# A change to a kernel

A Trainium2 kernel in Tile for eight cores. Each change is traced through the code before it is run; then its result is given, and at the end why.

## The inputs

From the reference program:

~~~python
D_MODEL = 1024
BATCH = 1
SEQ = 2048
DEPTH = 1
CTX_LEN = 256
GRID_W = 64
ROPE_THETA = 10000.0
Q_BLOCK = 128
LN_EPS = 1e-5
RMS_EPS = 1e-6
SUBLN_EPS = 1e-5
MLA_HEADS = 8
MLA_NOPE = 64
MLA_ROPE = 32
MLA_V = 64
MLA_Q_LORA = 384
MLA_KV_LORA = 256
MLA_WIDTH = MLA_HEADS * MLA_V
MLA_SCALE = (MLA_NOPE + MLA_ROPE) ** -0.5
DIFF_HEADS = 4
DIFF_HD = 64
DIFF_WIDTH = DIFF_HEADS * 2 * DIFF_HD
DIFF_SCALE = DIFF_HD ** -0.5
IN_SPLITS = (
    MLA_Q_LORA,
    MLA_KV_LORA,
    MLA_ROPE,
    MLA_WIDTH,
    DIFF_WIDTH,
    DIFF_WIDTH,
    DIFF_WIDTH,
    DIFF_WIDTH,
    2 * D_MODEL,
)
N_IN = sum(IN_SPLITS)
IN_OFFSETS = tuple(int(o) for o in np.cumsum(IN_SPLITS)[:-1])
ALPHA = (2 * DEPTH) ** 0.25
BETA = (8 * DEPTH) ** -0.25
kernel_name = "hybrid_mla_diffattn_dit_layer"
_drawn_inputs = setup_float32
def setup_float32(seed: int = 0) -> dict:
    key = jax.random.key(0)
    ks = jax.random.split(key, 20)
    nrm = lambda k, shape, s: jax.random.normal(k, shape, jnp.float32) * s
    L, D = DEPTH, D_MODEL
    return {
        "x": nrm(ks[0], (BATCH, SEQ, D), 1.0),
        "c": nrm(ks[1], (BATCH, D), 1.0),
        "ctx": nrm(ks[2], (BATCH, CTX_LEN, D), 1.0),
        "c_ctx": nrm(ks[3], (D,), 1.0),
        "w_mod": nrm(ks[4], (L, D, 3 * D), 0.5 * D ** -0.5),
        "b_mod": nrm(ks[5], (L, 3 * D), 0.01),
        "w_in": nrm(ks[6], (L, D, N_IN), D ** -0.5),
        "mla_q_norm": 1.0 + nrm(ks[7], (L, MLA_Q_LORA), 0.01),
        "mla_kv_norm": 1.0 + nrm(ks[8], (L, MLA_KV_LORA), 0.01),
        "w_uq": nrm(ks[9], (L, MLA_Q_LORA, MLA_HEADS * (MLA_NOPE + MLA_ROPE)), MLA_Q_LORA ** -0.5),
        "w_ukv": nrm(ks[10], (L, MLA_KV_LORA, MLA_HEADS * (MLA_NOPE + MLA_V)), MLA_KV_LORA ** -0.5),
        "diff_lambda": nrm(ks[11], (L, 4, DIFF_HD), 0.1),
        "diff_subln": 1.0 + nrm(ks[12], (L, 2 * DIFF_HD), 0.01),
        "w_oa": nrm(ks[13], (L, MLA_WIDTH, D), BETA * MLA_WIDTH ** -0.5),
        "w_ob": nrm(ks[14], (L, DIFF_WIDTH, D), BETA * DIFF_WIDTH ** -0.5),
        "w_out": nrm(ks[15], (L, D, D), BETA * D ** -0.5),
        "ln_g": 1.0 + nrm(ks[16], (L, D), 0.01),
        "ln_b": nrm(ks[17], (L, D), 0.01),
    }
def setup_float32(seed=0):
    import zlib
    import numpy as np
    out = dict(_drawn_inputs(seed))
    spreads = {}
    factors = {'ctx': 8.0,
     'c_ctx': 8.0,
     'b_mod': 8.0,
     'mla_q_norm': 8.0,
     'mla_kv_norm': 8.0,
     'w_uq': 8.0,
     'w_ukv': 6.794,
     'diff_lambda': 8.0,
     'diff_subln': 64.0,
     'w_oa': 6.748,
     'ln_g': 31.871,
     'ln_b': 32.84,
     'w_ob': 3.148}
    for name, (base, spread) in spreads.items():
        noise = np.random.default_rng([zlib.crc32(name.encode()), seed]).standard_normal(out[name].shape)
        drawn = base * np.exp(spread * noise) if base else spread * noise
        out[name] = __import__('jax').numpy.asarray(drawn.astype(out[name].dtype))
    for name, factor in factors.items():
        out[name] = (out[name] * factor).astype(out[name].dtype)
    return out
def setup_inputs():
    return {k: jnp.asarray(v).astype(jnp.bfloat16) for k, v in setup_float32(0).items()}
~~~

## The kernel

This version passes the check below. Parts that the changes do not touch are left out, as marked.

~~~python
import numpy as np
from contextlib import ExitStack
from concourse import mybir
import concourse.bass as bass
from concourse.kernels.custom_comms.mesh import tile_mesh_allgather_device, tile_mesh_alltoall_device
F32 = mybir.dt.float32
R32 = mybir.dt.float32r
BF = mybir.dt.bfloat16
ACT = mybir.ActivationFunctionType
ALU = mybir.AluOpType
AX = mybir.AxisListType
ALL = ("core_a", "core_b", "hbm")
GROUPS = [list(range(8))]
MLA_SCALE = 96.0 ** -0.5
DIFF_SCALE = 64.0 ** -0.5
ALPHA = 2.0 ** 0.25
def input_shard_spec():
    return {
        "x": (None, ALL, None),
        "w_mod": (None, None, ALL),
        "b_mod": (None, ALL),
    }
def _rope_rows(d_dim, half, tok):
    inv = 10000.0 ** (-np.arange(half, dtype=np.float64) / half)
    pos = [tok // 64, tok % 64]
    ang = np.zeros((d_dim, len(tok)))
    for d in range(d_dim):
        ang[d] = pos[d // (2 * half)] * inv[d % half]
    return np.cos(ang), np.sin(ang)
def _rope_perm(d_dim, half):
    p = np.zeros((d_dim, d_dim))
    for d in range(d_dim):
        if d % (2 * half) < half:
            p[d + half, d] = -1.0
        else:
            p[d - half, d] = 1.0
    return p
def kernel(tc, ins, outs):
# ... lines 39 to 43 left out
    for r in range(8):
# ... lines 45 to 47 left out
        td.append(np.tile(np.stack([cd, sd], 1)[:, :, None, :], (2, 1, 2, 1)))
        tq.append(np.tile(np.stack([cq_, sq_], 1), (4, 1, 1)))
# ... lines 50 to 57 left out
    E = mybir.EngineType
    with ExitStack() as st:
# ... lines 60 to 62 left out
        PE_ = tc.sbuf_pool(name="pe", bufs=1, side="right")
        pe = PE_.__enter__()
        WS = tc.sbuf_pool(name="wsm", bufs=3, side="right")
        wsm = WS.__enter__()
        PA = tc.sbuf_pool(name="pa", bufs=1, side="right")
        pa_ = PA.__enter__()
        psx = st.enter_context(tc.psum_pool(name="psx", bufs=1))
        PG = tc.psum_pool(name="psg0", bufs=7)
# ... lines 71 to 73 left out
        U = lambda f, *a: (lambda: f(*a))
        def gen(shape, dtype=F32, name="g"):
            return gen_pool[0].tile(shape, dtype, name=name, tag="g")
        def aux(shape, dtype=F32, name="x"):
            return psx.tile(shape, dtype, name=name, tag="x")
        def wtile(n, name="wg"):
            return wgp.tile([128, 8, n], BF, name=name, tag="wg")
        def stile(shape, name):
            return wsm.tile(shape, BF, name=name, tag="ws")
        def hold(t, src):
            nc.vector.tensor_copy(t, src)
        cin = per.tile([128, 2, 8], BF, name="cin")
        nc.sync.dma_start(out=cin[:, 0, :], in_=ins["c"][0].rearrange("(p k) -> p k", k=8))
        nc.sync.dma_start(out=cin[:, 1, :], in_=ins["c_ctx"].rearrange("(p k) -> p k", k=8))
        bm = per.tile([1, 384], BF, name="bm")
# ... lines 89 to 91 left out
        xo = per.tile([128, 2, 1024], BF, name="xo")
        nc.sync.dma_start(out=xo[:], in_=ins["x"][0].rearrange("(i p) d -> p i d", p=128))
        cstb = per.tile([128, 3, 128], BF, name="cstb")
        nc.sync.dma_start(out=cstb[:], in_=cst_d[:, :, :])
        idb, prd = cstb[:, 0, :], cstb[:, 1, :]
        co = pa_.tile([128, 2, 1024], BF, name="co")
        nc.sync.dma_start(out=co[:], in_=ins["ctx"][0].rearrange("(i p) d -> p i d", p=128))
        QTd = per.tile([128, 2176], BF, name="QTd")
        KTd = per.tile([128, 2304], BF, name="KTd")
        Vd = per.tile([128, 18, 129], BF, name="Vd")
        QT = per.tile([128, 2048], R32, name="QT")
        KT = per.tile([128, 2304], R32, name="KT")
        Vm = per.tile([128, 18, 65], BF, name="Vm")
        onf = pe.tile([128, 256], F32, name="onf")
        nc.gpsimd.memset(onf[:], 1.0)
        one4 = per.tile([1, 2, 2], BF, name="one4")
        nc.vector.memset(one4[:], 0.0)
        nc.vector.memset(one4[:, :, 0:1], 1.0)
        onesb = per.tile([128, 128], BF, name="onesb")
# ... lines 111 to 117 left out
        ones = pe.tile([128, 2], R32, name="ones")
        nc.vector.tensor_copy(ones[:], onf[:, 0:2])
        th = per.tile([128, 2, 8], F32, name="th")
        nc.scalar.activation(th[:], cin[:], ACT.Tanh, scale=0.5)
        s2 = per.tile([128, 2, 8], F32, name="s2")
        nc.vector.scalar_tensor_tensor(s2[:], th[:], 1.0, cin[:], op0=ALU.add, op1=ALU.mult)
        nc.vector.tensor_scalar(s2[:], s2[:], 0.5, None, op0=ALU.mult)
        sc = per.tile([128, 8, 2, 2], BF, name="sc")
# ... lines 126 to 132 left out
        for j in range(3):
            for k in range(8):
                nc.tensor.matmul(pm[:, j].rearrange("p v h -> p (v h)"), wm[:, k, j * 128:(j + 1) * 128], sc[:, k].rearrange("p v h -> p (v h)"), start=(k == 0), stop=False)
            nc.tensor.matmul(pm[:, j].rearrange("p v h -> p (v h)"), bm[0:1, j * 128:(j + 1) * 128], one4[:].rearrange("p v h -> p (v h)"), start=False, stop=True)
        m6 = per.tile([128, 3, 2], F32, name="m6")
        nc.vector.tensor_reduce(m6[:], pm[:], axis=AX.X, op=ALU.add)
        mod8 = per.tile([128, 8, 6], F32, name="mod8")
# ... lines 140 to 143 left out
        qnb = pe.tile([128, 5], BF, name="qnb")
        wc1 = stile([128, 8, 288], "wc1")
        wc2 = stile([128, 8, 384], "wc2")
        tabd = pe.tile([128, 2, 2, 256], BF, name="tabd")
        tabq = pe.tile([128, 2, 256], F32, name="tabq")
        wdk, wdq, wdv = wtile(512, "wdk"), wtile(512, "wdq"), wtile(512, "wdv")
        wukv = stile([128, 2, 8, 128], "wukv")
        wukvR = pe.tile([128, 2, 1024], R32, name="wukvR")
        wuqR = pe.tile([128, 3, 768], R32, name="wuqR")
        wcr = pe.tile([128, 2, 128], R32, name="wcr")
# ... lines 154 to 167 left out
        idf = per.tile([128, 128], F32, name="idf")
        nc.vector.tensor_copy(idf[:], idb)
        idr = per.tile([128, 128], R32, name="idr")
        nc.vector.tensor_copy(idr[:], idb)
        prq = pe.tile([128, 128], R32, name="prq")
        nc.vector.tensor_copy(prq[:], cstb[:, 2, :])
        xT = pa_.tile([128, 2, 8, 128], BF, name="xT")
        cT = pa_.tile([128, 2, 8, 128], BF, name="cT")
        pts_c = []
        for p in range(2):
            pt = gen([128, 8, 128], BF)
            for k in range(8):
                nc.tensor.transpose(pt[:, k, :], xo[:, p, k * 128:(k + 1) * 128], idb)
            nc.scalar.copy(xT[:, p], pt[:])
        for p in range(2):
            pt = gen([128, 8, 128], BF)
            for k in range(8):
                nc.tensor.transpose(pt[:, k, :], co[:, p, k * 128:(k + 1) * 128], idb)
            pts_c.append(pt)
        mod = per.tile([128, 24, 2], F32, name="mod")
        nc.vector.tensor_copy(mod[:].rearrange("p b v -> p (b v)"), mod8[:].rearrange("p r s -> p (r s)"))
        nc.vector.tensor_scalar(mod[:, 8:16, :], mod[:, 8:16, :], 1.0, None, op0=ALU.add)
        for p in range(2):
            nc.vector.tensor_copy(cT[:, p], pts_c[p][:])
        wcR = pa_.tile([128, 8, 672], R32, name="wcR")
        hr = pa_.tile([128, 8, 512], R32, name="hr")
        hball = per.tile([128, 8, 512], BF, name="hball")
        half = lambda t, k, o: t[:, k, o:o + 256].rearrange("p (a i) -> p a i", a=2)
        for k in range(8):
            nc.gpsimd.tensor_copy(wcR[:, k, 384:672], wc1[:, k, :])
            nc.vector.tensor_scalar(half(hr, k, 0), cT[:, :, k, :], mod[:, 8 + k, 1:2], mod[:, k, 1:2], op0=ALU.mult, op1=ALU.add)
            nc.scalar.activation(half(hr, k, 256), xT[:, :, k, :], ACT.Identity, scale=mod[:, 8 + k, 0:1], bias=mod[:, k, 0:1])
        for k in range(8):
            nc.vector.tensor_copy(wcR[:, k, 0:384], wc2[:, k, :])
        def warm(t, n):
            for i in range(n):
                nc.tensor.matmul(t[:], idb, xo[:, i % 2, 0:512], start=True, stop=True)
        warm(gen([128, 512]), 6)
        craw = pa_.tile([128, 2, 512], F32, name="craw")
        pkv = [gen([128, 512]) for _ in range(3)]
        for k in range(8):
            for t in range(3):
                lo = 384 + t * 128 if t < 2 else 544
                nc.tensor.matmul(pkv[t][:], wcR[:, k, lo:lo + 128], hr[:, k, :], start=(k == 0), stop=(k == 7))
        psr = gen([128, 4, 2])
        csqs = []
        for t in range(2):
            csq = wk.tile([128, 512], R32, name="csq", tag="w1")
            nc.scalar.activation(csq[:], pkv[t][:], ACT.Square)
            csqs.append(csq)
        nc.scalar.copy(KT[64:96, 0:256], pkv[2][96:128, 0:256])
        kraw = pa_.tile([128, 256], R32, name="kraw")
        nc.scalar.copy(kraw[:], pkv[2][:, 256:512])
        for k in range(8):
            nc.gpsimd.tensor_scalar(half(hball, k, 256), xT[:, :, k, :], mod[:, 8 + k, 0:1], mod[:, k, 0:1], op0=ALU.mult, op1=ALU.add)
        for t in range(2):
            nc.vector.tensor_copy(craw[:, t, :], pkv[t][:])
        qn = pe.tile([128, 5], F32, name="qn")
        nc.vector.tensor_copy(qn[:], qnb[:])
        cqR = pe.tile([128, 3, 256], R32, name="cqR")
        for i in range(4):
            for u in range(2):
                nc.tensor.matmul(psr[:, i, :], csqs[u][:, i * 128:(i + 1) * 128], ones[:], start=(u == 0), stop=(u == 1))
        prot = gen([128, 256])
        nc.tensor.matmul(prot[:], prq[:], kraw[:], start=True, stop=True)
        for k in range(8):
            nc.gpsimd.tensor_scalar(half(hball, k, 0), cT[:, :, k, :], mod[:, 8 + k, 1:2], mod[:, k, 1:2], op0=ALU.mult, op1=ALU.add)
        ka = pa_.tile([128, 256], F32, name="ka")
        kb = pa_.tile([128, 256], F32, name="kb")
        krs = pe.tile([128, 256], R32, name="krs")
        def rsqrt_steps(dst, src, n, eps, t):
            I32 = mybir.dt.int32
            v = nc.vector
            steps = []
            x = src
            if n is not None:
                x = t[1]
                steps.append(lambda: v.tensor_scalar(x, src, 1.0 / n, eps, op0=ALU.mult, op1=ALU.add))
            steps.append(lambda: v.tensor_scalar(dst.bitcast(I32), x.bitcast(I32), 1, None, op0=ALU.logical_shift_right))
            steps.append(lambda: v.tensor_scalar(dst.bitcast(I32), dst.bitcast(I32), -1, 0x5F3759DF, op0=ALU.mult, op1=ALU.add))
            for _ in range(3):
                steps.append(lambda: v.scalar_tensor_tensor(t[0], dst, -0.5, x, op0=ALU.mult, op1=ALU.mult))
                steps.append(lambda: v.tensor_tensor(t[0], t[0], dst, op=ALU.mult))
                steps.append(lambda: v.scalar_tensor_tensor(dst, t[0], 1.5, dst, op0=ALU.add, op1=ALU.mult))
            return steps
        def rsqrt(*a):
            for f in rsqrt_steps(*a):
                f()
        sK = pe.tile([64, 8, 256], BF, name="sK")
        sQ = pe.tile([64, 8, 256], BF, name="sQ")
        sV = pe.tile([128, 8, 2, 129], BF, name="sV")
        sMV = pe.tile([128, 8, 2, 65], BF, name="sMV")
        nc.gpsimd.memset(sV[:, :, :, 128:129], 1.0)
        nc.gpsimd.memset(sMV[:, :, :, 64:65], 2.0)
        def qk_mm(w, jj):
            pq_ = gen([128, 2, 256])
            for b in range(2):
                j = 2 * jj + b
                for k in range(8):
                    nc.tensor.matmul(pq_[:, b, :], w[:, k, j * 128:(j + 1) * 128], hball[:, k, 256:512], start=(k == 0), stop=(k == 7))
            qk = wk.tile([128, 2, 256], BF, name="qk", tag="w1")
            nc.scalar.copy(qk[:], pq_[:])
            return qk, jj
        def qk_rope(st_, dst, between=()):
            qk, jj = st_
            between = list(between) + [lambda: None] * 4
            pr = gen([128, 2, 256])
            nc.tensor.matmul(pr[:], prd, qk[:], start=True, stop=True)
            t1 = wk.tile([128, 2, 256], BF, name="t1", tag="w2")
            nc.vector.tensor_tensor(t1[:], qk[:], tabd[:, 0], op=ALU.mult)
            between[0]()
            t2 = wk.tile([128, 2, 256], BF, name="t2", tag="w3")
            nc.vector.tensor_tensor(t2[:], pr[:], tabd[:, 1], op=ALU.mult)
            between[1]()
            for o in range(2):
                nc.vector.tensor_tensor(dst[:, 4 * jj + o:4 * jj + o + 3:2, :], t1[64 * o:64 * o + 64], t2[64 * o:64 * o + 64], op=ALU.add)
                between[2 + o]()
        a0 = qk_mm(wdk, 0)
        rc6 = pe.tile([128, 3, 4], F32, name="rc6")
        nc.vector.tensor_scalar(rc6[:, 1], psr[:, :, 0], 1.0 / 256, 1e-6, op0=ALU.mult, op1=ALU.add)
        steps = rsqrt_steps(rc6[:, 2], rc6[:, 1], None, None, (rc6[:, 0],))
        a1 = qk_mm(wdk, 1)
        qk_rope(a0, sK, steps[0:4])
        b0 = qk_mm(wdq, 0)
        qk_rope(a1, sK, steps[4:8])
        b1 = qk_mm(wdq, 1)
        qk_rope(b0, sQ, steps[8:])
        dgs = []
        for i in range(4):
            dg = pa_.tile([128, 128], F32, name=f"dgr{i}")
            nc.vector.tensor_scalar(dg[:], idf[:], rc6[:, 2, i:i + 1], None, op0=ALU.mult)
            dgs.append(dg)
        def v_mm(t):
            pv = gen([128, 4, 128])
            for k in range(8):
                nc.tensor.matmul(pv[:].rearrange("p a b -> p (a b)"), hball[:, k, 256 + t * 128:384 + t * 128], wdv[:, k, :], start=(k == 0), stop=(k == 7))
            nc.scalar.copy(sV[:, 0::2, t, 0:128], pv[:])
            nc.scalar.copy(sV[:, 1::2, t, 0:128], pv[:])
        v_mm(0)
        qk_rope(b1, sQ)
        v_mm(1)
        for k in range(2):
            nc.gpsimd.tensor_copy(wukvR[:, k, 0:512].rearrange("p (h n) -> p h n", h=8), wukv[:, k, :, 0:64])
            nc.gpsimd.tensor_copy(wukvR[:, k, 512:1024].rearrange("p (h n) -> p h n", h=8), wukv[:, k, :, 64:128])
        for k in range(3):
            nc.gpsimd.tensor_copy(wuqR[:, k, 0:256].rearrange("p (h n) -> p h n", h=8), wuq[:, k, :, 64:96])
            nc.gpsimd.tensor_copy(wuqR[:, k, 256:768].rearrange("p (h n) -> p h n", h=8), wuq[:, k, :, 0:64])
        nc.scalar.copy(wcr[:], wukv[:, :, bass.ds(pid_act, 1), :].rearrange("p k o n -> p k (o n)"))
        pid_pe = nc.tensor.partition_id()
        pkc = gen([64, 256])
        for k in range(8):
            nc.tensor.matmul(pkc[:], wdk[:, k, bass.ds(pid_pe * 64, 64)], hball[:, k, 0:256], start=(k == 0), stop=(k == 7))
        nc.scalar.copy(KTd[0:64, 0:256], pkc[:])
        pv = gen([128, 2, 128])
        for i in range(2):
            for k in range(8):
                nc.tensor.matmul(pv[:, i, :], hball[:, k, i * 128:(i + 1) * 128], wdv[:, k, bass.ds((pid_pe // 2) * 128, 128)], start=(k == 0), stop=(k == 7))
        nc.scalar.copy(Vd[:, 0:2, 0:128], pv[:])
        def exchange(pairs):
            with tc.collective(replica_groups=GROUPS, shared_outs=[o for o, _ in pairs], sems=len(pairs)) as cc:
                for (o, i), sem in zip(pairs, cc.sems):
                    if len(i.shape) == 3:
                        cc.remote_dma_broadcast_einops(o, i, remote_sem=sem, rearrange="R p S f -> S p R f")
                    else:
                        cc.remote_dma_broadcast_einops(o, i, remote_sem=sem, repeat="R p f -> S p R f")
                for (o, _), sem in zip(pairs, cc.sems):
                    cc.wait_inc(sem, 16, acquire=[o])
        exchange([(KTd[0:64, 256:2304].rearrange("d (r i) -> d r i", r=8), sK[:]),
                  (QTd[0:64, 0:2048].rearrange("d (r i) -> d r i", r=8), sQ[:]),
                  (Vd[:, 2:18, :].rearrange("p (r t) d -> p r (t d)", r=8), sV[:].rearrange("p h t d -> p h (t d)"))])
        nc.vector.tensor_tensor(ka[96:128], kraw[96:128], tabq[96:128, 0, :], op=ALU.mult)
        nc.vector.tensor_tensor(kb[96:128], prot[96:128], tabq[96:128, 1, :], op=ALU.mult)
        nc.vector.tensor_tensor(krs[64:96], ka[96:128], kb[96:128], op=ALU.add)
        kax = per.tile([64, 1], F32, name="kax")
        kab = per.tile([64, 1], BF, name="kab")
        nc.vector.tensor_reduce(kax[:], KTd[0:64, 256:2304], axis=AX.X, op=ALU.max, apply_absolute_value=True)
        nc.vector.tensor_scalar(kab[:], kax[:], -1.01, None, op0=ALU.mult)
        def chunk(Q, rows, c):
            return Q[0:rows, 0:2048].rearrange("d (r p i) -> d p r i", r=8, p=2)[:, c // 2, 4 * (c % 2):4 * (c % 2) + 4, :]
        HD = dict(i=0, Q=QTd, K=KTd, mr=64, sr=128, V=Vd, dv=128, scale=DIFF_SCALE)
        HM = dict(i=1, Q=QT, K=KT, mr=96, sr=128, V=Vm, dv=64, scale=MLA_SCALE)
        nmax = per.tile([128, 2, 4, 4], R32, name="nmax")
        xmax = per.tile([128, 2, 5], F32, name="xmax")
        rcp = per.tile([128, 2, 1], F32, name="rcp")
        xmr = per.tile([128, 5], F32, name="xmr")
        nmr = per.tile([128, 4], F32, name="nmr")
        def max_piece(H, c, qt, g):
            nm, mx = nmax[:, H["i"], c], xmax[:, qt % 2]
            q0 = (4 * (c % 2) + qt) * 256 + (c // 2) * 128
            n = 512 if g < 4 else 256
            pm_ = gen([128, 512])
            nc.tensor.matmul(pm_[:, 0:n], H["Q"][0:H["mr"], q0:q0 + 128], H["K"][0:H["mr"], g * 512:g * 512 + n], start=True, stop=True)
            nc.vector.tensor_reduce(mx[:, g:g + 1], pm_[:, 0:n], axis=AX.X, op=ALU.max)
            if g == 4:
                nc.vector.tensor_reduce(nm[:, qt:qt + 1], mx, axis=AX.X, op=ALU.max, negate=True)
        def max_full(H, c):
            return [(0.26 if g < 4 else 0.13, U(max_piece, H, c, qt, g)) for qt in range(4) for g in range(5)] + [(0.3, U(max_end, H, c))]
        def max_bound(H, c):
            qa = wk.tile([64, 4, 128], BF, name="qa", tag="w2") if c == 0 else p2.tile([64, 4, 128], BF, name=f"qa{c}")
            fs["qa", c] = qa
            nc.scalar.activation(qa[:], chunk(H["Q"], 64, c), ACT.Abs)
        def max_bound2(H, c):
            qa, pb = fs["qa", c], gen([128, 4])
            for qt in range(4):
                nc.tensor.matmul(pb[:, qt:qt + 1], qa[:, qt, :], kab[:], start=True, stop=True)
            nm = nmax[:, H["i"], c]
            nc.vector.scalar_tensor_tensor(nm, pb[:], 60.0 / DIFF_SCALE, nm, op0=ALU.add, op1=ALU.min)
        def max_ctx(H, c, u):
            pm_ = gen([128, 2, 256])
            for i in range(2):
                q0 = (4 * (c % 2) + 2 * u + i) * 256 + (c // 2) * 128
                nc.tensor.matmul(pm_[:, i, :], H["Q"][0:H["mr"], q0:q0 + 128], H["K"][0:H["mr"], 0:256], start=True, stop=True)
            nc.vector.tensor_reduce(nmax[:, H["i"], c, 2 * u:2 * u + 2], pm_[:], axis=AX.X, op=ALU.max, negate=True)
        def max_end(H, c):
            nm = nmax[:, H["i"], c]
            ptm = gen([1, 4, 128])
            for qt in range(4):
                nc.tensor.matmul(ptm[:, qt, :], nm[:, qt:qt + 1], idr[:], start=True, stop=True)
            r = H["mr"]
            nc.scalar.copy(chunk(H["Q"], r + 1, c)[r:r + 1], ptm[:])
# ... lines 388 to 392 left out
        for i in range(4):
            nc.tensor.matmul(rkv[:, i * 128:(i + 1) * 128], onf[:, 0:128], dgs[i][:], start=True, stop=True)
        rkvs = wk.tile([128, 512], F32, name="rkvs", tag="w1")
        nc.scalar.copy(rkvs[:], rkv[:])
        csqq, pcs = [], []
        def cq_mm(t, k0, k1):
            if k0 == 0:
                pcs.append((aux if t == 2 else gen)([128, 256]))
            for k in range(k0, k1):
                nc.tensor.matmul(pcs[t][:], wcR[:, k, t * 128:(t + 1) * 128], hr[:, k, 256:512], start=(k == 0), stop=(k == 7))
            if k1 == 8:
                csq = wk.tile([128, 256], R32, name="csq", tag=("w2", "w1", "w3")[t])
                csqq.append(csq)
                nc.scalar.activation(csq[:], pcs[t][:], ACT.Square)
                if t == 2:
                    nc.vector.tensor_scalar(cqR[:, t, :], pcs[t][:], qn[:, t:t + 1], None, op0=ALU.mult)
                else:
                    nc.scalar.activation(cqR[:, t, :], pcs[t][:], ACT.Copy, scale=qn[:, t:t + 1])
        cq_mm(0, 0, 8)
# ... lines 412 to 415 left out
        ckv = pe.tile([128, 2, 512], R32, name="ckv")
# ... lines 417 to 422 left out
        PS = tc.sbuf_pool(name="ps", bufs=1, side="right")
        ps_ = PS.__enter__()
        sMK = ps_.tile([64, 8, 256], R32, name="sMK")
        sMQ = ps_.tile([96, 8, 256], R32, name="sMQ")
# ... lines 427 to 432 left out
        rq = ps_.tile([128, 1, 256], F32, name="rq")
        rq2 = ps_.tile([128, 3, 2], F32, name="rq2")
        def cq_sums():
            pq = gen([128, 2, 2])
            for i in range(2):
                for t in range(3):
                    nc.tensor.matmul(pq[:, i, :], csqq[t][:, i * 128:(i + 1) * 128], ones[:], start=(t == 0), stop=(t == 2))
            nc.vector.tensor_scalar(rq2[:, 1], pq[:, :, 0], 1.0 / 384, 1e-6, op0=ALU.mult, op1=ALU.add)
            rsqrt(rq2[:, 2], rq2[:, 1], None, None, (rq2[:, 0],))
            fs["dgq"] = [ps_.tile([128, 128], F32, name=f"dgq{i}") for i in range(2)]
            for i in range(2):
                nc.vector.tensor_scalar(fs["dgq"][i][:], idf[:], rq2[:, 2, i:i + 1], None, op0=ALU.mult)
        def cq_rsqrt():
            rqp = gen([128, 256])
            for i in range(2):
                nc.tensor.matmul(rqp[:, i * 128:(i + 1) * 128], onf[:, 0:128], fs["dgq"][i][:], start=True, stop=True)
            nc.scalar.copy(rq[:, 0, :], rqp[:])
        def mla_k(jj):
            pk = gen([128, 2, 256])
            for b in range(2):
                j = 2 * jj + b
                for k in range(2):
                    nc.tensor.matmul(pk[:, b, :], wukvR[:, k, j * 128:(j + 1) * 128], ckv[:, k, 256:512], start=(k == 0), stop=(k == 1))
            nc.scalar.copy(sMK[:, 4 * jj:4 * jj + 3:2, :], pk[0:64])
            nc.vector.tensor_copy(sMK[:, 4 * jj + 1:4 * jj + 4:2, :], pk[64:128])
        def mla_v(t):
            pv = gen([128, 8, 64])
            for k in range(2):
                nc.tensor.matmul(pv[:].rearrange("p a b -> p (a b)"), ckv[:, k, 256 + t * 128:384 + t * 128], wukvR[:, k, 512:1024], start=(k == 0), stop=(k == 1))
            nc.scalar.copy(sMV[:, :, t, 0:64], pv[:])
        def mla_kv_ctx():
            pkn = gen([128, 256])
            for k in range(2):
                nc.tensor.matmul(pkn[:], wcr[:, k, :], ckv[:, k, 0:256], start=(k == 0), stop=(k == 1))
            nc.scalar.copy(KT[0:64, 0:256], pkn[0:64, :])
            pvm = gen([128, 2, 64])
            for i in range(2):
                for k in range(2):
                    nc.tensor.matmul(pvm[:, i, :], ckv[:, k, i * 128:(i + 1) * 128], wcr[:, k, 64:128], start=(k == 0), stop=(k == 1))
            nc.scalar.copy(Vm[:, 0:2, 0:64], pvm[:])
        def mla_rope():
            pr_ = gen([128, 2, 256])
            for b in range(2):
                for k in range(3):
                    nc.tensor.matmul(pr_[:, b, :], wuqR[:, k, b * 128:(b + 1) * 128], cqR[:, k, :], start=(k == 0), stop=(k == 2))
            qs = ps_.tile([128, 2, 256], R32, name="qs")
            nc.vector.tensor_tensor(qs[:], pr_[:], rq[:].to_broadcast([128, 2, 256]), op=ALU.mult)
            ta = ps_.tile([128, 2, 256], F32, name="ta")
            for b in range(2):
                nc.gpsimd.tensor_tensor(ta[:, b, :], qs[:, b, :], tabq[:, 0, :], op=ALU.mult)
            fs["rope"] = qs, ta
        def mla_nope(jj):
            pn = gen([128, 2, 256])
            for b in range(2):
                j = 2 * jj + b
                for k in range(3):
                    nc.tensor.matmul(pn[:, b, :], wuqR[:, k, 256 + j * 128:384 + j * 128], cqR[:, k, :], start=(k == 0), stop=(k == 2))
            for o in range(2):
                nc.vector.tensor_tensor(sMQ[0:64, 4 * jj + o:4 * jj + o + 3:2, :], pn[64 * o:64 * o + 64], rq[64 * o:64 * o + 64].to_broadcast([64, 2, 256]), op=ALU.mult)
        def mla_rope_end():
            qs, ta = fs["rope"]
            prt = gen([128, 2, 256])
            nc.tensor.matmul(prt[:], prq[:], qs[:], start=True, stop=True)
            tb = ps_.tile([128, 2, 256], F32, name="tb")
            for b in range(2):
                nc.vector.tensor_tensor(tb[:, b, :], prt[:, b, :], tabq[:, 1, :], op=ALU.mult)
            for hh in range(4):
                nc.vector.tensor_tensor(sMQ[64:96, hh:hh + 5:4, :], ta[32 * hh:32 * hh + 32], tb[32 * hh:32 * hh + 32], op=ALU.add)
        def mla_exchange():
            exchange([(KT[64:96, 256:2304].rearrange("d (r i) -> d r i", r=8), krs[64:96]),
                      (KT[0:64, 256:2304].rearrange("d (r i) -> d r i", r=8), sMK[:]),
                      (Vm[:, 2:18, :].rearrange("p (r t) d -> p r (t d)", r=8), sMV[:].rearrange("p h t d -> p h (t d)")),
                      (QT[0:96, :].rearrange("d (r i) -> d r i", r=8), sMQ[:])])
        wgs = {}
        scr = per.tile([1, 16], BF, name="scr")
        def after(i, src):
            nc.sync.dma_start(out=scr[0:1, i:i + 1], in_=src)
        def gate_load(b):
            base = (672, 2720, 3232, 3744, 4256, 4768)[b]
            wgs[b] = wtile(512)
            nc.sync.dma_start(out=wgs[b][:], in_=w_in[:, :, base:base + 512])
# ... lines 514 to 519 left out
        gT = p2.tile([128, 8, 256], BF, name="gT")
        thT = p2.tile([128, 16, 256], BF, name="thT")
        def gate_unit(b, jj):
            box = {}
            def mm(i, k0):
                if "p" not in box:
                    box["p"] = aux([128, 2, 256])
                j = 2 * jj + i
                for k in range(k0, k0 + 4):
                    nc.tensor.matmul(box["p"][:, i, :], wgs[b][:, k, j * 128:(j + 1) * 128], hball[:, k, 256:512], start=(k == 0), stop=(k == 7))
            def end():
                pg, j0 = box["p"], b * 4 + 2 * jj
                if b < 2:
                    tg = wk.tile([128, 2, 256], BF, name="tg", tag="w2")
                    gg = wk.tile([128, 2, 256], BF, name="gg", tag="w3")
                    nc.scalar.activation(tg[:], pg[:], ACT.Tanh, scale=0.5)
                    nc.scalar.copy(gg[:], pg[:])
                    nc.gpsimd.tensor_tensor(tg[:], tg[:], gg[:], op=ALU.mult)
                    nc.gpsimd.tensor_tensor(gT[:, j0:j0 + 2, :], tg[:], gg[:], op=ALU.add)
                else:
                    nc.scalar.activation(thT[:, j0 - 8:j0 - 6, :], pg[:], ACT.Tanh, scale=0.5)
            def last():
                mm(1, 4)
                end()
            last.frees = True
            return [(0.5, U(mm, 0, 0)), (0.5, U(mm, 0, 4)), (0.5, U(mm, 1, 0)), (0.5, last)]
        sub = per.tile([128, 1], F32, name="sub")
        subb = per.tile([128, 1], BF, name="subb")
        nlam = per.tile([128, 1], F32, name="nlam")
        fo = woab = wout = lng = lnb = dl = gbc = og1 = st6 = mv = epst = None
        def open_last():
# ... lines 551 to 554 left out
            woab = fo.tile([128, 8, 1024], BF, name="woab")
            wout = fo.tile([128, 8, 1024], BF, name="wout")
            nc.sync.dma_start(out=subb[:], in_=ins["diff_subln"][0].rearrange("(p o) -> p o", o=1))
            lng = fo.tile([128, 1024], BF, name="lng")
            lnb = fo.tile([128, 1024], BF, name="lnb")
            nc.sync.dma_start(out=lng[:], in_=ins["ln_g"][0].partition_broadcast(128))
            nc.sync.dma_start(out=lnb[:], in_=ins["ln_b"][0].partition_broadcast(128))
            dl = fo.tile([128, 4, 64], BF, name="dl")
# ... lines 563 to 576 left out
            gbc = fo.tile([128, 1024], BF, name="gbc")
            og1 = fo.tile([128, 2, 8, 512], BF, name="og")
            st6 = fo.tile([128, 2, 6], F32, name="st6")
            mv = fo.tile([128, 6], F32, name="mv")
            epst = fo.tile([128, 1], F32, name="epst")
            nc.gpsimd.memset(epst[:], 1e-5 / ALPHA ** 2)
        def prep_lam():
            nc.vector.tensor_scalar(sub[:], subb[:], 0.5 * (1.0 - (0.8 - 0.6)), None, op0=ALU.mult)
            lp = fo.tile([128, 2, 64], F32, name="lp")
            nc.vector.tensor_tensor(lp[:], dl[:, 0::2, :], dl[:, 1::2, :], op=ALU.mult)
            ls = fo.tile([128, 2], F32, name="ls")
            nc.vector.tensor_reduce(ls[:], lp[:], axis=AX.X, op=ALU.add)
            le = fo.tile([128, 2], F32, name="le")
            nc.scalar.activation(le[:], ls[:], ACT.Exp)
            fs["le"] = le
        def prep_lam2():
            le = fs["le"]
            nc.vector.tensor_tensor(nlam[:], le[:, 1:2], le[:, 0:1], op=ALU.subtract)
            nc.vector.tensor_scalar(nlam[:], nlam[:], -(0.8 - 0.6), None, op0=ALU.add)
        def prep_wob(k):
            nc.gpsimd.tensor_scalar(woab[:, 4 + k, :], woab[:, 4 + k, :], sub[:], None, op0=ALU.mult)
        dg8 = p2.tile([128, 8, 128], BF, name="dg8")
        def prep_diag(j):
            nc.gpsimd.tensor_scalar(dg8[:, j, :], idb, mod[:, 16 + j, 0:1], 0.5 / ALPHA, op0=ALU.mult, op1=ALU.mult)
        def prep_gate(h):
            pgb = aux([128, 4, 128])
            for j in range(4):
                nc.tensor.matmul(pgb[:, j, :], onesb[:], dg8[:, 4 * h + j, :], start=True, stop=True)
            nc.scalar.copy(gbc[:, h * 512:(h + 1) * 512], pgb[:].rearrange("p a b -> p (a b)"))
        prep_gates = [U(prep_gate, 0), U(prep_gate, 1)]
        for f in prep_gates:
            f.frees = True
        def prep_wout(k):
            nc.gpsimd.tensor_tensor(wout[:, k, :], wout[:, k, :], gbc[:], op=ALU.mult)
        oDa = p2.tile([128, 16, 128], BF, name="oDa")
        oD = [oDa[:, 8 * p:8 * p + 8] for p in range(2)]
        oM = [p2.tile([128, 8, 64], BF, name=f"oM{p}") for p in range(2)]
        rD = [p2.tile([128, 8, 128], BF, name=f"rD{p}") for p in range(2)]
        rM = [p2.tile([128, 8, 64], BF, name=f"rM{p}") for p in range(2)]
        def norm_d(p):
            od = fo.tile([128, 4, 128], F32, name="od")
            nc.vector.scalar_tensor_tensor(od[:], rD[p][:, 1::2, :], nlam[:], rD[p][:, 0::2, :], op0=ALU.mult, op1=ALU.add)
            sq = fo.tile([128, 4, 128], F32, name="sq")
            nc.vector.tensor_tensor(sq[:], od[:], od[:], op=ALU.mult)
            ms = fo.tile([128, 4], F32, name="ms")
            nc.vector.tensor_reduce(ms[:], sq[:], axis=AX.X, op=ALU.add)
            mt = fo.tile([128, 3, 4], F32, name="mt")
            rsqrt(mt[:, 2], ms[:], 128.0, 1e-5, (mt[:, 0], mt[:, 1]))
            odn = fo.tile([128, 4, 128], BF, name=f"odn{p}")
# ... lines 626 to 628 left out
        def trans(p, m):
            if m == 0:
                fs["oT", p] = fo.tile([128, 8, 128], BF, name=f"oT{p}")
            oT = fs["oT", p]
            ptt = gen([128, 4, 128], BF)
            lo = 4 - 4 * m
            for t in range(4):
                src = fs["odn", p][:, t, :] if m == 0 else rM[p][:, 2 * t:2 * t + 2, :].rearrange("p a b -> p (a b)")
                nc.tensor.transpose(ptt[:, t, :], src, idb)
            nc.vector.tensor_tensor(oT[:, lo:lo + 4, :], ptt[:], gT[:, lo:lo + 4, p * 128:(p + 1) * 128], op=ALU.mult)
        def branch(p, m, h):
            box = {}
            lo = 4 - 4 * m
            def mm(j):
                if j == 0:
                    box["p"] = gen([128, 4, 128])
                    if (m, h) == (0, 0):
                        fs["ub", p] = fo.tile([128, 8, 128], BF, name=f"ub{p}")
                        fs["uT", p] = fo.tile([128, 8, 128], BF, name=f"uT{p}")
                oT, pa = fs["oT", p], box["p"]
                dc = (h * 4 + j) * 128
                for k in range(4):
                    nc.tensor.matmul(pa[:, j, :], woab[:, lo + k, dc:dc + 128], oT[:, lo + k, :], start=(k == 0), stop=(k == 3))
                if j < 3:
                    return
                ub, uT = fs["ub", p], fs["uT", p]
                hs = slice(h * 4, h * 4 + 4)
                if m == 0:
                    nc.vector.scalar_tensor_tensor(ub[:, hs, :], thT[:, 8 + h * 4:12 + h * 4, p * 128:(p + 1) * 128], 1.0, pa[:], op0=ALU.add, op1=ALU.mult)
                else:
                    ua = fo.tile([128, 4, 128], BF, name="ua")
                    nc.vector.scalar_tensor_tensor(ua[:], thT[:, hs, p * 128:(p + 1) * 128], 1.0, pa[:], op0=ALU.add, op1=ALU.mult)
                    nc.vector.tensor_tensor(uT[:, hs, :], ua[:], ub[:, hs, :], op=ALU.add)
            return [(0.27, U(mm, j)) for j in range(4)]
        def zx(p, h):
            fs["z", h] = gen([128, 512])
            nc.tensor.matmul(fs["z", h][:], idb, xo[:, p, h * 512:(h + 1) * 512], start=True, stop=False)
        def zhalf(p, h):
            def mm(j):
                pz = fs["z", h]
                nc.tensor.matmul(pz[:], fs["uT", p][:, j, :], wout[:, j, h * 512:(h + 1) * 512], start=False, stop=(j == 7))
                if j == 7:
                    nc.vector.bn_stats(out=st6[:, h, :], in_=pz[:])
            return [(0.27, U(mm, j)) for j in range(8)]
        def lnorm(p, fast):
            nc.vector.bn_aggr(out=mv[:, 0:2], in_=st6[:])
            if fast:
                nc.scalar.activation(mv[:, 2:3], mv[:, 1:2], ACT.Sqrt, bias=epst[:])
            else:
                rsqrt(mv[:, 3:4], mv[:, 1:2], 1.0, 1e-5 / ALPHA ** 2, (mv[:, 4:5], mv[:, 5:6]))
            zn = [fo.tile([128, 512], BF, name=f"zn{p}{h}") for h in range(2)]
            t = [fo.tile([128, 512], F32, name="zt0"), fo.tile([128, 512], BF if fast else F32, name=f"zt1{p}")]
# ... lines 681 to 687 left out
            if fast:
                nc.vector.tensor_tensor(t[1][:], t[1][:], g[:, 512:1024], op=ALU.mult)
                nc.vector.tensor_tensor(zn[1][:], t[1][:], b[:, 512:1024], op=ALU.add)
            else:
                nc.vector.scalar_tensor_tensor(t[1][:], z1[:], mean, g[:, 512:1024], op0=ALU.subtract, op1=ALU.mult)
                nc.vector.scalar_tensor_tensor(zn[1][:], t[1][:], rstd, b[:, 512:1024], op0=ALU.mult, op1=ALU.add)
            fs["zn", p] = zn
        def send(cc, p, og):
            for h in range(2):
                cc.remote_dma_broadcast_einops(og[h], fs["zn", p][h][:], remote_sem=cc.sems[h], repeat="R p f -> S p R f")
            for h in range(2):
                cc.wait_inc(cc.sems[h], 16, acquire=[og[h]])
        def store(p, og):
            o4 = out[0].rearrange("(r a i) d -> a i r d", r=8, a=2)[p]
            for h in range(2):
                nc.sync.dma_start(out=o4[:, :, h * 512:(h + 1) * 512], in_=og[h])
        def send0():
            og = fs["og"] = [wtile(512, f"og{h}")[:] for h in range(2)]
            with tc.collective(replica_groups=GROUPS, shared_outs=og, sems=2) as cc:
                send(cc, 0, og)
        chunks = [(HD, c) for c in range(4)] + [(HM, c) for c in range(4)]
        ptr = p2.tile([128, 2, 128], BF, name="ptr")
        okf = p2.tile([128, 4, 4], BF, name="okf")
# ... lines 711 to 713 left out
        def scores(H, c, kt, i):
            if i < 4 * 18 or i % 3 < 2:
                ps = pst.tile([128, 4, 128], F32, name="ps")
            else:
                ps = (gen if i < 5 * 18 + 12 else aux)([128, 4, 128])
            nc.tensor.matmul(ps[:], H["K"][0:H["sr"], kt * 128:(kt + 1) * 128], chunk(H["Q"], H["sr"], c), start=True, stop=True)
            pt = pp.tile([128, 4, 128], BF, name="pt")
            nc.scalar.activation(pt[:], ps[:], ACT.Exp, scale=H["scale"])
            return pt
        def accumulate(H, po, pt, kt):
            per_bank = 4 // len(po)
            for qt in range(4):
                nc.tensor.matmul(po[qt // per_bank][:, qt % per_bank, :], pt[:, qt, :], H["V"][:, kt, :],
                                 start=(kt == 0 and qt % per_bank == 0), stop=(kt == 17), skip_group_check=True)
        def finish(H, c, po):
            dv, n = H["dv"], po[0].shape[1]
            rc = wk.tile([128, 4, 1], F32, name="rc")
            o = (oD if dv == 128 else oM)[c // 2]
            for bk in range(len(po)):
                b = slice(bk * n, (bk + 1) * n)
                r = 4 * (c % 2) + bk * n
                nc.vector.reciprocal(rc[:, b, :], po[bk][:, :, dv:dv + 1])
                if bk:
                    for j in range(n):
                        nc.scalar.activation(o[:, r + j, :], po[bk][:, j, 0:dv], ACT.Copy, scale=rc[:, bk * n + j, :])
                else:
                    nc.vector.tensor_tensor(o[:, r:r + n, :], po[bk][:, :, 0:dv], rc[:, b, :].to_broadcast([128, n, dv]), op=ALU.mult)
            if H["i"] == 0:
                nc.vector.tensor_scalar(okf[:, c, :], rc[:, :, 0], 1e20, None, op0=ALU.is_lt)
        def s_kt(i):
            n, kt = steps_[i]
            H, c = chunks[n]
            pts[i] = scores(H, c, kt, i)
        def pv_kt(i):
            n, kt = steps_[i]
            H, c = chunks[n]
            if kt == 0:
                nb = 1 if H["dv"] == 64 else 2
                pos[n] = [psa.tile([128, 4 // nb, H["dv"] + 1], F32, name="po") for _ in range(nb)]
            po = pos[n]
            accumulate(H, po, pts.pop(i), kt)
            if kt == 17:
                finish(H, c, po)
        flg = {}
        def flag(lo, hi):
            w = (hi - lo) * 4
            pf = gen([1, w])
            nc.tensor.matmul(pf[:], onesb[:, 0:1], okf[:, lo:hi, :].rearrange("p a b -> p (a b)"), start=True, stop=True)
            fs_ = p2.tile([1, 2], F32, name=f"fs{lo}")
            nc.vector.tensor_reduce(fs_[:, 0:1], pf[:], axis=AX.X, op=ALU.add)
            fi = p2.tile([1, 1], mybir.dt.int32, name=f"fi{lo}")
            nc.vector.tensor_scalar(fi[:], fs_[:, 0:1], 128.0 * w - 0.5, None, op0=ALU.is_lt)
            flg[lo] = fi
        def redo(lo, hi):
            v = nc.values_load(flg[lo][0:1, 0:1], min_val=0, max_val=1)
            with tc.If(v > 0):
                with tc.For_i(2 * lo, 2 * hi, 1) as i:
                    off = (i // 4) * 128 + ((i // 2) % 2) * 1024 + (i % 2) * 512
                    for qt in range(2):
                        for g in range(5):
                            n = 512 if g < 4 else 256
                            pm_ = gen([128, 512])
                            nc.tensor.matmul(pm_[:, 0:n], QTd[0:64, bass.ds(off + qt * 256, 128)], KTd[0:64, g * 512:g * 512 + n], start=True, stop=True)
                            nc.vector.tensor_reduce(xmr[:, g:g + 1], pm_[:, 0:n], axis=AX.X, op=ALU.max)
                        nc.vector.tensor_reduce(nmr[:, qt:qt + 1], xmr[:], axis=AX.X, op=ALU.max, negate=True)
                    ptm = gen([1, 2, 128])
                    for qt in range(2):
                        nc.tensor.transpose(ptm[:, qt, :], nmr[:, qt:qt + 1], idf[:])
                    qc = lambda r0, r1: QTd[r0:r1, bass.ds(off, 512)].rearrange("d (r p i) -> d p r i", r=2, p=2)[:, 0]
                    nc.vector.tensor_copy(qc(64, 65), ptm[:])
                    po = gen([128, 2, 129])
                    for kt in range(18):
                        ps = aux([128, 2, 128])
                        nc.tensor.matmul(ps[:], KTd[:, kt * 128:(kt + 1) * 128], qc(0, 128), start=True, stop=True)
                        nc.scalar.activation(ptr[:], ps[:], ACT.Exp, scale=DIFF_SCALE)
                        for qt in range(2):
                            nc.tensor.matmul(po[:, qt, :], ptr[:, qt, :], Vd[:, kt, :], start=(kt + qt == 0), stop=(kt == 17), skip_group_check=True)
                    nc.vector.reciprocal(rcp[:], po[:, :, 128:129])
                    nc.vector.tensor_tensor(oDa[:, bass.ds(2 * i, 2), :], po[:, :, 0:128], rcp[:].to_broadcast([128, 2, 128]), op=ALU.mult)
        def run(pieces):
            for _, f in pieces:
                f()
        def spread_over(pieces, lo, hi, slots):
            total = sum(c for c, _ in pieces) + 1e-9
            at = 0.0
            for c, f in pieces:
                slots[min(hi - 1, lo + int((hi - lo) * at / total))].append(f)
                at += c
        def run_slot(n, kt):
            for f in slots[n][kt]:
                f()
        whole = lambda pieces: (sum(c for c, _ in pieces), U(run, pieces))
        Z = lambda f, *a: [(0.0, U(f, *a))]
        S3 = 18
        slots = [[[] for _ in range(S3)] for _ in range(8)]
        every = [slots[n][q] for n in range(8) for q in range(S3)]
        for n in range(3):
            H, c = chunks[n + 1]
            spread_over(Z(max_bound, H, c), 4, 5, slots[n])
            spread_over([(0.3, U(max_ctx, H, c, 0)), (0.3, U(max_ctx, H, c, 1)), (0.3, U(max_bound2, H, c)), (0.3, U(max_end, H, c))], 8, 15, slots[n])
        mla_prep = [cq_sums, U(mla_v, 0), U(mla_v, 1), mla_kv_ctx, cq_rsqrt, mla_rope, U(mla_nope, 0), U(mla_nope, 1), mla_rope_end, mla_exchange, open_last]
        spread_over([(1.0, f) for f in mla_prep], 1, 12, slots[0])
        maxima = []
        for c in range(4):
            *pieces, end = max_full(HM, c)
            maxima += pieces[:4] + ends + pieces[4:] if c else pieces
            ends = [end]
        inner = [every[i] for i in range(S3, 4 * S3 - 1) if i % S3 > 1]
        spread_over(maxima, 0, len(inner), inner)
        spread_over(ends, 2, 3, slots[4])
        gates = [[] for _ in every]
        spread_over([p for b in (1, 4, 5) for jj in range(2) for p in gate_unit(b, jj)] + [(0.4, f) for f in prep_gates] + [p for jj in range(2) for p in gate_unit(3, jj)], 6, 4 * S3 + 2, gates)
        for n in range(1, 5):
            b = n * S3 + 1
            fs_b = [f for q in range(b - 1, b + 2) if q < len(every) for f in gates[q]]
            ends = [i for i, f in enumerate(fs_b) if getattr(f, "frees", False)]
            cut = ends[0] + 1 if ends else len(fs_b)
            gates[b - 1], gates[b], gates[b + 1] = [], fs_b[:cut], fs_b[cut:]
        for q, g in enumerate(gates):
            for i, f in enumerate(g):
                every[q].insert(2 * i + 1, f)
        spread_over([(1, U(prep_diag, j)) for j in range(8)], 2, S3, slots[1])
        spread_over([(1, prep_lam), (1, prep_lam2)] + [(1, U(prep_wob, k)) for k in range(4)], 5, 12, slots[2])
        spread_over([(1, U(prep_wout, k)) for k in range(8)], 4, S3, slots[3])
        spread_over([whole(gate_unit(b, jj)) for b in (2, 0) for jj in range(2)], 12, S3 + 10, slots[4] + slots[5])
        spread_over(Z(flag, 0, 4), 3, 4, slots[4])
        spread_over(Z(redo, 0, 4) + Z(exchange, [(rD[p][:], oD[p]) for p in range(2)]), 7, 8, slots[4])
        spread_over(Z(norm_d, 0), 13, 14, slots[4])
        spread_over(Z(norm_d, 1), 3, 4, slots[5])
        spread_over(Z(trans, 0, 0), 9, 10, slots[5])
        spread_over(branch(0, 0, 0) + branch(0, 0, 1), 11, S3, slots[5])
        spread_over(Z(exchange, [(rM[0][:], oM[0][:])]), 1, 2, slots[6])
        spread_over(Z(trans, 0, 1), 5, 6, slots[6])
        spread_over(branch(0, 1, 0) + branch(0, 1, 1) + [(0.3, U(zx, 0, 0)), (0.3, U(zx, 0, 1))] + zhalf(0, 0) + zhalf(0, 1), 6, 15, slots[6])
        spread_over(Z(trans, 1, 0) + Z(lnorm, 0, False) + Z(send0), 16, 17, slots[6])
        spread_over(branch(1, 0, 0) + branch(1, 0, 1), 7, 17, slots[7])
        s_kt(0)
        s_kt(1)
        mla_k(0)
        mla_k(1)
        for i, (n, kt) in enumerate(steps_):
            if n >= 4:
                run_slot(n, kt)
            for a in ((2,) if n < 4 else (2, 3) if kt % 2 == 0 else ()):
                if i + a < len(steps_):
                    s_kt(i + a)
            if n < 4:
                run_slot(n, kt)
            if i:
                pv_kt(i - 1)
        pv_kt(len(steps_) - 1)
        nc.scalar.activation(mv[:, 5:6], epst[:], ACT.Sqrt)
        exchange([(rM[1][:], oM[1][:])])
        for h in range(2):
            fs["z", h] = pst.tile([128, 512], F32, name="ps")
        for i in range(5):
            for h in range(2):
                nc.tensor.matmul(fs["z", h][:], idb, xo[:, 1, h * 512:(h + 1) * 512], start=True, stop=(i < 4))
        after(11, rM[1][0:1, 7, 63:64])
        store(0, fs["og"])
        og = [og1[:, h] for h in range(2)]
        with tc.collective(replica_groups=GROUPS, shared_outs=og, sems=2) as cc:
            trans(1, 1)
            for h in range(2):
                run(branch(1, 1, h))
            for h in range(2):
                run(zhalf(1, h))
            lnorm(1, True)
            send(cc, 1, og)
        store(1, og)
~~~

## The check

Each version is built for the chip and then run in the instruction-level simulator with its race detector on. The run must end, and the outputs must be finite and agree with the reference within bounds. A version can fail by a data race, a semaphore race, a deadlock, NaN or inf, wrong values, a read of memory that it has not written, or a refusal by the build. The simulator fills memory that was never written with NaN and refuses most reads of bytes that still belong to an earlier tile. Tile gives a tile its slot at its first write; tiles of one tag take their slots in the order in which the code first writes them, while other ready work may be reordered; a deadlock over slots is found when the kernel is built.

## Change 1, to the kernel above

~~~diff
--- before.py
+++ after.py
@@ -225,11 +225,6 @@
         qn = pe.tile([128, 5], F32, name="qn")
         nc.vector.tensor_copy(qn[:], qnb[:])
         cqR = pe.tile([128, 3, 256], R32, name="cqR")
-        for i in range(4):
-            for u in range(2):
-                nc.tensor.matmul(psr[:, i, :], csqs[u][:, i * 128:(i + 1) * 128], ones[:], start=(u == 0), stop=(u == 1))
-        prot = gen([128, 256])
-        nc.tensor.matmul(prot[:], prq[:], kraw[:], start=True, stop=True)
         for k in range(8):
             nc.gpsimd.tensor_scalar(half(hball, k, 0), cT[:, :, k, :], mod[:, 8 + k, 1:2], mod[:, k, 1:2], op0=ALU.mult, op1=ALU.add)
         ka = pa_.tile([128, 256], F32, name="ka")
@@ -283,6 +278,11 @@
                 nc.vector.tensor_tensor(dst[:, 4 * jj + o:4 * jj + o + 3:2, :], t1[64 * o:64 * o + 64], t2[64 * o:64 * o + 64], op=ALU.add)
                 between[2 + o]()
         a0 = qk_mm(wdk, 0)
+        for i in range(4):
+            for u in range(2):
+                nc.tensor.matmul(psr[:, i, :], csqs[u][:, i * 128:(i + 1) * 128], ones[:], start=(u == 0), stop=(u == 1))
+        prot = gen([128, 256])
+        nc.tensor.matmul(prot[:], prq[:], kraw[:], start=True, stop=True)
         rc6 = pe.tile([128, 3, 4], F32, name="rc6")
         nc.vector.tensor_scalar(rc6[:, 1], psr[:, :, 0], 1.0 / 256, 1e-6, op0=ALU.mult, op1=ALU.add)
         steps = rsqrt_steps(rc6[:, 2], rc6[:, 1], None, None, (rc6[:, 0],))
@@ -820,15 +820,26 @@
             ends = [end]
         inner = [every[i] for i in range(S3, 4 * S3 - 1) if i % S3 > 1]
         spread_over(maxima, 0, len(inner), inner)
-        spread_over(ends, 2, 3, slots[4])
+        spread_over(ends, 1, 2, slots[4])
         gates = [[] for _ in every]
         spread_over([p for b in (1, 4, 5) for jj in range(2) for p in gate_unit(b, jj)] + [(0.4, f) for f in prep_gates] + [p for jj in range(2) for p in gate_unit(3, jj)], 6, 4 * S3 + 2, gates)
-        for n in range(1, 5):
+        late = [(q, f) for q in range(4 * S3 - 8, 4 * S3 + 2) for f in gates[q]]
+        for q in range(4 * S3 - 8, 4 * S3 + 2):
+            gates[q] = [f for q2, f in late[:-2] if q2 == q]
+        gates[4 * S3 + 1] = [f for _, f in late[-2:]]
+        for n in range(1, 4):
             b = n * S3 + 1
-            fs_b = [f for q in range(b - 1, b + 2) if q < len(every) for f in gates[q]]
-            ends = [i for i, f in enumerate(fs_b) if getattr(f, "frees", False)]
-            cut = ends[0] + 1 if ends else len(fs_b)
-            gates[b - 1], gates[b], gates[b + 1] = [], fs_b[:cut], fs_b[cut:]
+            segs = [[]]
+            for q in range(b - 4, b + 2):
+                for f in gates[q]:
+                    segs[-1].append(f)
+                    if getattr(f, "frees", False):
+                        segs.append([])
+                gates[q] = []
+            at = max(range(len(segs)), key=lambda i: len(segs[i]))
+            gates[b - 3] = [f for sg in segs[:at] for f in sg]
+            gates[b] = segs[at]
+            gates[b + 1] = [f for sg in segs[at + 1:] for f in sg]
         for q, g in enumerate(gates):
             for i, f in enumerate(g):
                 every[q].insert(2 * i + 1, f)
@@ -844,7 +855,7 @@
         spread_over(branch(0, 0, 0) + branch(0, 0, 1), 11, S3, slots[5])
         spread_over(Z(exchange, [(rM[0][:], oM[0][:])]), 1, 2, slots[6])
         spread_over(Z(trans, 0, 1), 5, 6, slots[6])
-        spread_over(branch(0, 1, 0) + branch(0, 1, 1) + [(0.3, U(zx, 0, 0)), (0.3, U(zx, 0, 1))] + zhalf(0, 0) + zhalf(0, 1), 6, 15, slots[6])
+        spread_over(branch(0, 1, 0) + branch(0, 1, 1) + [(0.3, U(zx, 0, 0)), (0.3, U(zx, 0, 1))] + zhalf(0, 0) + zhalf(0, 1), 7, 15, slots[6])
         spread_over(Z(trans, 1, 0) + Z(lnorm, 0, False) + Z(send0), 16, 17, slots[6])
         spread_over(branch(1, 0, 0) + branch(1, 0, 1), 7, 17, slots[7])
         s_kt(0)
~~~

### Trace

1. The hunks in order.
 - Hunk 1 removes the `psr` sum matmuls and the `prot` matmul from before the gpsimd `hball` loop.
 - Hunk 2 puts them after `a0 = qk_mm(wdk, 0)`. This touches PSUM tag `g` and `wk` tag `w1` (`csq`, `qk`).
 - Hunk 3 moves the last `max_end` from `slots[4][2]` to `slots[4][1]`, pushes the last two late gate pieces to index 73, and regroups gate pieces around n = 1..3. This touches the PSUM tag `x`.
 - Hunk 4 starts the `branch(0,1,*)`/`zx`/`zhalf` spread at 7 instead of 6 in `slots[6]`.

2. Hunks 1 and 2, names. `psr = gen([128, 4, 2])` is still created earlier. Its first write is now after `pq_` of `a0`, and its first read, `rc6[:, 1]` from `psr[:, :, 0]`, follows the matmuls. `prot` is read only in `kb[96:128]`, after the exchange. Both reads find bytes written under that name, and `csqs`, `ones`, `prq`, `kraw` all exist by then.

3. Slots of tag `g`, with `PG` at `bufs=7`. The old order was pkv0, pkv1, pkv2, psr, prot, pq(a0), pq(a1). The new order is pkv0..2, pq(a0), psr, prot, pq(a1). If none of these were released that is seven tiles in all. The `pkv` tiles go free after the Square, `craw`, `kraw` and KT copies, none of which needs `psr`. The earlier transposes and the warm tile are freed by copies or by the end of the warm matmuls. No tile in `g` waits on a later one.

4. Tag `w1`. The first writes are csq0, csq1, qk(a0), qk(a1). Could `qk(a0)`, written by `nc.scalar.copy(qk[:], pq_[:])`, need csq0's slot while csq0's readers now stand behind it in the code? The depth of `wk` is left out. With one slot, csq1 would need csq0 released, yet csq0's last read (i=3, u=0) follows a read of csq1 (i=0, u=1) into the same bank. The passing version could not build that way, so there are at least two. With two, the `qk` copy on ScalarE waits for the four u=0 matmuls. Those run on TensorE, need only csq0, csq1, `ones` and a free `g` bank (step 3), and nothing of `qk`. The first TensorE instruction that needs `qk` is `prd` in `qk_rope(a0, ...)`, which comes later. The wait therefore ends; it costs time at most.

5. Accumulation in `psr`. For each i, u=0 has `start` and u=1 has `stop`, on columns 2i..2i+1 of one bank. The Trainium skill's page on PSUM says a `first_mm` clears bits of the whole bank, not data. Group i is complete before group i+1 starts, so the later clears harm nothing. The operands are unchanged.

6. Hunk 3, `max_end`. `ends` then holds only `max_end(HM, 3)`. Its `max_piece` calls sit in `inner`, indices 20..70, all before index 73. Row 96 of its chunk is first needed by scores of n=7, from i=126. In tag `g`, at i=72 the loop calls `s_kt(74)` (74 % 3 = 2, so gen) and `s_kt(75)`. At i=73 comes `ptm`, and `s_kt(77)` only at i=74. Formerly `ptm` ran at i=74 ahead of `s_kt(77)`, since n >= 4 runs the slot first. The order ps74, ptm, ps77 is unchanged.

7. Gate positions. The total is 24·0.5 + 2·0.4 + 8·0.5 = 16.8 over 68 slots from 6. Piece k of the first 24 lands at 6 + int(2.0238k): 6, 8, 10, 12, 14, 16, 18, 20, ... 50, 52. The `prep_gate` pieces land at 54 and 56. Unit (3,0) lands at 57, 59, 61, 63, and unit (3,1) at 65, 67, 69, 71.

8. The `late` lines. The assignment `gates[4 * S3 + 1] = [...]` replaces the list at 73. Is a piece lost there? `late` covers 64..73 and holds exactly 65, 67, 69, 71. `late[:-2]` keeps `mm(0,0)` at 65 and `mm(0,4)` at 67. Index 73 receives `mm(1,0)` and `last`. Nothing of `late[:-2]` had q = 73, so four pieces go in and four come out.

9. That unit now holds the `x` bank from 65 to 73. Does another `aux` user first write in between? `prep_gate` is at or before 56, `redo` uses `aux` at index 79, the whole units of b = 2 and 0 start at 72+12 = 84, and scores use `aux` only from i = 102. `cq_mm` is over long before. The single slot is not contested. At 73, `insert(1)` and `insert(3)` on `[max_end]` give max_end, mm, last, in order.

10. The regrouping, each trip.
 - n=1, b=19, window 15..20: k5, k6, k7. `segs` is [[5,6,7],[]], at = 0, so `gates[19]` gets all three and `gates[16]`, `gates[20]` are empty. k4 stays at 14 and k8 at 22.
 - n=2, b=37, window 33..38: k14, k15 (frees), k16. `gates[37]` = [14, 15] and `gates[38]` = [16].
 - n=3, b=55, window 51..56: k23 (frees), then both `prep_gate`. `segs` is [[23],[p0],[p1],[]] and `max` takes the first, so `gates[55]` = [23] and `gates[56]` = [p0, p1].
 Order is kept throughout and no unit is split by another `aux` user.

11. `gbc` reaches `prep_wout`. Both halves are written at index 56; `prep_wout(0)` stands at `slots[3][4]`, index 58. `dg8` is written by `prep_diag` in `slots[1]`, done by 35. `thT` blocks of b = 3 (columns 4..7) are first read by `branch(0,1,1)` in `slots[6]`, long after 73. The weight tile of b = 3 is released two slots later than before. The order of the `wg` loads is partly left out, but the next user shown, `og` in `send0`, comes at index 124.

12. Hunk 4. The sum is 8·0.27 + 0.6 + 16·0.27 = 7.08. The first piece is at 7, after `trans(0,1)` at 5. The last, with at = 6.81, gives 7 + int(7.69) = 14, before `lnorm(0)` at 16. The order among the `g` tiles (two branches, z0, z1, then `trans(1,0)`) is the same as before.

13. Leftover names. `ends` and `cut` are not read after the loop, and `at` in the loop does not meet the local of `spread_over`. No collective, semaphore or shape alters, so all cores still issue the same exchanges in the same order.

14. Weighing. No fault was found. The riskiest new access is the `qk` write into a `w1` slot that `csq` may still hold; it closes because the `psr` matmuls need nothing from `qk`. Next is the overwrite of `gates[73]`, closed by the count in step 8. What remains uncertain is the unseen pool depths. The forecast is that the version passes.

Verdict before the run: it passes the check (chance of passing: 90 in 100).

### Result

The version passed the check.

## Why change 1 passed

A near version read memory that it had not written, or went out of bounds:

~~~text
concourse.bass_interp.WorkerFailure: Worker process crashed during simulation: 1 (exit code 1), 2 (exit code 1), 3 (exit code 1), 4 (exit code 1), 5 (exit code 1), 6 (exit code 1), 7 (exit code 1), 8 (exit code 1)
Worker 1 raised RuntimeError: Attempt to read data for psum tensor x_2046 (id: 233) accessed memory that's potentially conflicting with
- x_1802 (line 78, id: 192)
(The other workers' errors are in this exception's `raised`, and on stderr.)
~~~

From that version to this one:

~~~diff
--- before.py
+++ after.py
@@ -824,6 +824,8 @@
         gates = [[] for _ in every]
         spread_over([p for b in (1, 4, 5) for jj in range(2) for p in gate_unit(b, jj)] + [(0.4, f) for f in prep_gates] + [p for jj in range(2) for p in gate_unit(3, jj)], 6, 4 * S3 + 2, gates)
-        tail_ = [gates[q].pop() for q in range(4 * S3 + 1, 4 * S3 - 8, -1) if gates[q]][:2]
-        gates[4 * S3 + 1] = tail_[::-1]
+        late = [(q, f) for q in range(4 * S3 - 8, 4 * S3 + 2) for f in gates[q]]
+        for q in range(4 * S3 - 8, 4 * S3 + 2):
+            gates[q] = [f for q2, f in late[:-2] if q2 == q]
+        gates[4 * S3 + 1] = [f for _, f in late[-2:]]
         for n in range(1, 4):
             b = n * S3 + 1
~~~

The place most likely to break is the move of the last two gate pieces to index 73. Unit b = 3, jj = 1 has four pieces, at 65, 67, 69 and 71. The near version's `[gates[q].pop() for q in range(4 * S3 + 1, 4 * S3 - 8, -1) if gates[q]][:2]` pops all four before the slice keeps two. `mm(0, 0)` and `mm(0, 4)` are taken out of `gates` and dropped. `mm(1, 0)` then makes the `aux` tile and fills only `[:, 1, :]`, yet `end` reads the whole `pg[:]` in the `ACT.Tanh` activation.

Half of that read lies on bytes the new tile never wrote. With `bufs=1` for `psx`, they belong to an earlier `x` tile. The message says this of `x_2046` and `x_1802`; that the reader is this activation is likely, since the message names no instruction.

The passing version lists all pieces in `late`, puts `late[:-2]` back at their own indices and only the last two at 73. All four run in order, and no other `aux` tile is first written between 65 and 73.

The rule is stated in the section on the check, and the message bears it out: most reads of bytes still belonging to an earlier tile are refused, this one among them.

On a chip. No chip run of this version is shown, and a pass in the simulator leaves that open.

The trace in hindsight. Step 8 decided it, "four pieces go in and four come out"; step 9 added that no other `aux` user comes between. Recounting gives 65, 67, 69, 71 from a total of 16.8 over 68 slots, so both hold. Step 4 rests on an unseen `wk` depth, and reasons that one slot could not have built; step 11 rests in part on the left-out order of weight loads. The pass settles, for this check, the doubts about pool depths and the `qk` slot. Step 14 ranks that `qk` write as riskiest, while the near version broke at the place it ranked second.

To carry over. When a change moves pieces of work between schedule lists, count the pieces before and after: a slice taken after popping drops work silently, and a reader of the whole PSUM tile then meets the unwritten part.
